# A change to a kernel

A Trainium2 kernel in raw Bass. Each change is traced through the code before it is run; then its result is given, and at the end why.

## The inputs

From the reference program:

~~~python
D_MODEL = 1024
BATCH = 1
SEQ = 256
DEPTH = 2
N_MIXERS = 2
N_A = (DEPTH + 1) // 2
N_B = DEPTH // 2
EPS = 1e-6
A_HEADS = 4
A_DQK = D_MODEL // 8
A_DV = D_MODEL // 4
A_CHUNK = 64
A_TOK = 2 * A_HEADS * A_DQK + 2 * A_HEADS * A_DV + 2 * A_HEADS
B_HEADS = 16
B_KV_HEADS = 2
B_GROUP = B_HEADS // B_KV_HEADS
B_HD = D_MODEL // 16
B_WINDOW = 128
B_BLOCK = 128
B_TOK = (B_HEADS + 2 * B_KV_HEADS) * B_HD
ROT_DIM = B_HD // 4
ROPE_THETA = 500000.0
N_MEM = 256
M_HEADS = 4
M_HD = D_MODEL // 8
M_Q = M_HEADS * M_HD
A_IN = A_TOK + M_Q
B_IN = B_TOK + M_Q
A_OUT = A_HEADS * A_DV + M_Q
B_OUT = B_HEADS * B_HD + M_Q
D_FF = 256 * ((8 * D_MODEL // 3 + 255) // 256)
DEPTH_2 = 1
CHUNK = 64
SSD_EXPAND = 2
SSD_INNER = SSD_EXPAND * D_MODEL
SSD_HEAD_DIM = 64
SSD_HEADS = SSD_INNER // SSD_HEAD_DIM
SSD_GROUPS = 4
SSD_HPG = SSD_HEADS // SSD_GROUPS
SSD_STATE = 128
SSD_CONV = 4
SSD_XBC = SSD_INNER + 2 * SSD_GROUPS * SSD_STATE
SCONV_DIM = D_MODEL
SCONV_K = 3
def setup_inputs(seed=0):
    out = dict(first_inputs(seed))
    for name, value in second_inputs(seed + 1).items():
        if name != "x":
            out[name + "_2"] = value
    return out
def setup_inputs(seed=0):
    import zlib
    import numpy as np
    out = dict(_drawn_inputs(seed))
    spreads = {}
    factors = {'mem_norm_g': 8.0,
     'ffn2_norm_g': 2.892,
     'xa_q_norm_g': 8.0,
     'xa_k_norm_g': 8.0,
     'a_h_norm_g': 3.782,
     'b_q_norm_g': 8.0,
     'b_k_norm_g': 8.0,
     'b_sinks': 200.0,
     'ssd_conv_b_2': 30.692,
     'norm_mix_w_2': 3.495,
     'd_skip_2': 57.0,
     'ssd_norm_w_2': 41.845,
     'norm_ffn_w_2': 5.353}
    for name, (base, spread) in spreads.items():
        noise = np.random.default_rng([zlib.crc32(name.encode()), seed]).standard_normal(out[name].shape)
        drawn = base * np.exp(spread * noise) if base else spread * noise
        out[name] = __import__('jax').numpy.asarray(drawn.astype(out[name].dtype))
    for name, factor in factors.items():
        out[name] = (out[name] * factor).astype(out[name].dtype)
    return out
~~~

## The kernel

This version passes the check below. Parts that the changes do not touch are left out, as marked.

~~~python
from contextlib import ExitStack
import concourse.bass as bass
import numpy as np
from concourse import mybir
F32 = mybir.dt.float32
F32R = mybir.dt.float32r
I32 = mybir.dt.int32
ALU = mybir.AluOpType
ACT = mybir.ActivationFunctionType
AXX = mybir.AxisListType.X
P = 128
T = 256
D = 1024
# ... lines 14 to 16 left out
RING = 3
UNIT = 2048
EPS = 1e-6
# ... lines 20 to 25 left out
SETS = {"lnexp": "natural_log_exp_and_others", "silu": "silu_and_others", "exp": "exp_and_others"}
# ... lines 27 to 34 left out
    def at(self, step):
        return self.known[step] if self.known else 1
def plan_units():
    first, opens = {}, []
    def add(name, pattern):
        first[name] = len(opens)
        opens.extend(c == "g" for c in pattern)
# ... lines 42 to 64 left out
def build(nc, a, out, known=None):
    U, OPENS = plan_units()
    NU = len(OPENS)
    fills = [sum(OPENS[v] for v in range(u + 1) if v % RING == u % RING) for u in range(NU)]
    counts = {e: Count((known or {}).get(e)) for e in ("vec", "act", "pe", "pool", "root")}
    vec, act_, pe_, pool_, root_ = (counts[e] for e in ("vec", "act", "pe", "pool", "root"))
    with ExitStack() as ctx:
        def sb(name, shape, dt=F32):
            return ctx.enter_context(nc.sbuf_tensor(name, shape, dt))
        def sem(name):
            return ctx.enter_context(nc.semaphore(name))
        w_raw = sb("w_raw", [P, RING, UNIT])
        w_hi = sb("w_hi", [P, RING, UNIT], F32R)
        w_lo = sb("w_lo", [P, RING, UNIT], F32R)
# ... lines 79 to 81 left out
        y_hi = sb("y_hi", [P, 16, T], F32R)
        y_lo = sb("y_lo", [P, 16, T], F32R)
# ... lines 84 to 86 left out
        ssq, rn_v, rn_y, rn_t, rcol = norms[:, 0:4], norms[:, 4:6], norms[:, 6:8], norms[:, 8:10], norms[:, 10:12]
        ident = sb("ident", [P, P])
        ones = sb("ones", [P, P])
        cols = sb("cols", [P, 3, P])
# ... lines 91 to 103 left out
        small = sb("small", [P, 64])
# ... lines 105 to 107 left out
        ps = ctx.enter_context(nc.psum_tensor("ps", [P, 8, 512], F32))
        STAT = 7
        def KB(at, size):
# ... lines 111 to 117 stand in the diff
        memin = tiles(KB(24, 8), D)
        fin_gain, x_gain, yout = KB(12, 4), tiles(KB(16, 8), D), tiles(KB(24, 8), D)
        w_landed = [sem(f"w_landed{s}") for s in range(RING)]
        w_rounded = sem("w_rounded")
        w_split = sem("w_split")
        w_used = sem("w_used")
# ... lines 124 to 130 stand in the diff
        fin_loaded = sem("fin_loaded")
        x_new = sem("x_new")
        xh_ready, xl_ready = sem("xh_ready"), sem("xl_ready")
        squared, stat_done = sem("squared"), sem("stat_done")
# ... lines 135 to 140 stand in the diff
        def row_src(w, r, c):
            v = w[bass.ds(r, 512), :].rearrange("(k p) c -> p k c", p=P)[:, :, bass.ds(c, 512)]
# ... lines 143 to 146 left out
        FFNS = [(a["ffn1_w_in"][0], a["ffn1_w_in"][0], FF, a["ffn1_w_out"][0]), (a["ffn2_w_in"][0], a["ffn2_w_in"][0], FF, a["ffn2_w_out"][0]),
                (a["ffn1_w_in"][1], a["ffn1_w_in"][1], FF, a["ffn1_w_out"][1]), (a["ffn2_w_in"][1], a["ffn2_w_in"][1], FF, a["ffn2_w_out"][1]),
                (a["w_gate_2"][0], a["w_up_2"][0], 0, a["w_down_2"][0])]
        def gu_src(f, half, i):
            gate, up, at, _ = FFNS[f]
# ... lines 152 to 156 left out
        vec_rows = []
# ... lines 158 to 176 left out
        vector("b_k", a["b_k_norm_g"], 1)
        vector(tuple(f"sconv_w{k}" for k in range(3)), m128(a["sconv_w_2"][0]), 24)
# ... lines 179 to 185 stand in the diff
        PHASES = [("mem", "mem", None), ("ffn0", "ffn0", None), ("mixa", "mix0", 0.5), ("ffn1", "ffn1", 1.0),
                  ("ffn2", "ffn2", 0.5), ("mixb", "mix1", 0.5), ("ffn3", "ffn3", 1.0), ("ssd", "ssd", 0.5),
                  ("ffn4", "ffn4", 0.5),
                  ("final", "final", 1.0)]
        MIXES = [p[0] for p in PHASES if not p[0].startswith("ffn")]
# ... lines 191 to 203 stand in the diff
            return (4 + (U[{"ssd": "dt"}.get(name, name)] + 2) % RING, STAT)[k // 2 % 2]
        def block_of(n, k):
            return ps[:, turn_bank(n, k), (k % 2) * T:(k % 2) * T + T]
# ... lines 207 to 281 left out
        def bank(u):
            return 4 + u % RING
        def wide(ap, n=2):
            return ap.unsqueeze(1).broadcast_to([ap.shape[0], n, ap.shape[1]])
# ... lines 286 to 312 stand in the diff
                if f == 4:
                    sp.dma_start(fin_gain, a["final_norm_w_2"].partition_broadcast(P)).then_inc(fin_loaded, 16)
                with sp.Fori(0, (NI - 3) // 2) as n:
                    for j in range(2):
                        i, v = 3 + j, u + 8 + 3 * j
                        gate_up(v, 2 * n + i, n)
# ... lines 319 to 325 stand in the diff
                for j in range(2):
                    sp.dma_start(gate_bias[:, j:j + 1], a["a_gate_b"][0][4 * j:4 * j + 4].unsqueeze(1)).then_inc(loaded, 16)
                for dst, src in ((dt_bias, a["dt_bias_2"]), (a_log, a["a_log_2"])):
                    sp.dma_start(dst, src[0].unsqueeze(1)).then_inc(loaded, 16)
                for dst, src in ((sinks[:, :], a["b_sinks"]), (d_all, a["d_skip_2"]), (pos, a["positions"])):
# ... lines 331 to 340 stand in the diff
                                      + [A_TOK, A_TOK + 256] + [2 * D + 256 * k for k in range(4)]):
                    load(U["mixa"] + j, g_src(a["a_w_in"][0], c))
                for j in range(6):
                    load(U["mixa_out"] + j, d_src(a["a_w_out"][0], 256 * j))
# ... lines 345 to 349 left out
            def ssd():
# ... lines 351 to 371 left out
                for j in range(4):
                    load(U["w_o"] + j, d_src(a["w_o_2"][0], 256 * j))
            for name, _, _ in PHASES:
                if name.startswith("ffn"):
# ... lines 376 to 389 stand in the diff
            pool.memset(rows[:, :, :], 0.0).then_inc(pool_done, pool_("rows 0"))
            pool.memset(ones[:, :], 1.0).then_inc(pool_done, pool_("ones"))
            pool.memset(ident[:, :], 0.0).then_inc(pool_done, pool_("ident 0"))
            pool.wait_ge(pool_done, pool_.at("ident 0"))
            pool.affine_select(out=ident[:, :], in_=ident[:, :], compare_op=ALU.not_equal, fill=1.0, base=0,
                               pattern=[[-1, P]], channel_multiplier=1).then_inc(pool_done, pool_("ident"))
            def fill(dst, name, steps):
                pool.memset(dst, 0.0).then_inc(pool_done, pool_(name + " 0"))
# ... lines 398 to 454 left out
        def _(act):
            roots = [0]
# ... lines 457 to 475 stand in the diff
                    act.wait_ge(x_new, 4 * (n - 2) + tt + 3)
                act.activation(sq_out[:, tt], (x if n else memin)[:, tt], ACT.Square, accum_out=ssq[:, tt:tt + 1]).then_inc(squared, 1)
            def norm(n, gain, u):
                round_(u + 1)
                high(n, gain, 0)
                round_(u + 2)
# ... lines 482 to 491 stand in the diff
                act.activation(y, y, ACT.Exp, scale=-0.5).then_inc(rs_act, 1)
            def ffn(f, n, gain):
# ... lines 494 to 542 left out
                    step(u + 8 + 6 * (bodies - 1), NI - 2, 1)
                    step(u + 11 + 6 * (bodies - 1), NI - 1, 0)
# ... lines 545 to 565 stand in the diff
                    evacuated(u + j)
                    q = xq[:, 2 * j:2 * j + 2]
                    act.activation(xsq[:, 2 * j:2 * j + 2], q, ACT.Square).then_inc(act_done, act_(f"{tag} xsq {j}"))
                    act.activation(q, q, ACT.Identity, scale=gain_qk[:, layer:layer + 1]).then_inc(act_done, act_(f"{tag} xq {j}"))
            def mem_exps(tag, p):
                act.wait_ge(vec_done, vec.at(f"{tag} m -max"))
                for h in range(4):
                    for tt in range(2):
                        c = 2 * h + tt
                        act.activation(p[:, c], ps[:, h, tt * T:tt * T + T], ACT.Exp, scale=m_r[:, c:c + 1], bias=m_stat[:, c:c + 1],
                                       accum_out=m_sum[:, c:c + 1]).then_inc(act_done, act_(f"{tag} m exp {c}"))
# ... lines 577 to 634 left out
                def high(j):
                    act.wait_ge(vec_done, vec.at(f"A y {j}"))
                    act.activation(y_hi[:, 2 * j:2 * j + 2], a_h[:, 2 * j:2 * j + 2], ACT.Copy).then_inc(act_done, act_(f"A hi {j}"))
# ... lines 638 to 718 left out
            def ssd(n, gain):
# ... lines 720 to 799 left out
                for j in range(4):
# ... lines 801 to 807 left out
                    for t in range(2):
                        act.activation(tiles(sc_v[:, q])[:, t], tiles(sc_prod[:, q])[:, t], ACT.Identity,
                                       scale=col("sconv_w2", 2 * j + t)).then_inc(act_done, act_(f"S stap {j} {t}"))
# ... lines 811 to 822 left out
            def branch_gate(name, g):
                for tt in range(2):
# ... lines 825 to 827 left out
                    act.activation(s_gate[name, tt][:, 512 * g:512 * g + 512], ps[:, gate_bank(g, tt), :], ACT.Tanh,
                                   scale=r_half[:, tt:tt + 1]).then_inc(act_done, act_(f"S {name} {g} {tt}"))
            def z_square(i):
                act.wait_ge(vec_done, vec.at(f"S yz {i}"))
                act.activation(s_z[i], s_x[:, 2 * i:2 * i + 2], ACT.Square).then_inc(act_done, act_(f"S zsq {i}"))
            def high_tiles(ks):
# ... lines 834 to 840 stand in the diff
                    ffn(int(name[3:]), n, gain)
# ... lines 842 to 856 stand in the diff
            def split(u, i=0):
                if isinstance(i, int) and u + 6 * i >= NU:
                    return
                s = u % RING
# ... lines 861 to 866 stand in the diff
                    dve.wait_ge(xh_ready, 8 * n + (k | 1) + 1)
                    dve.scalar_tensor_tensor(out=xl[:, k], in0=block_of(n, k), scalar=col(gain, k),
                                             in1=xh[:, k].bitcast(F32), op0=ALU.mult,
                                             op1=ALU.subtract).then_inc(xl_ready, 1)
            def add(n, factor, u, j):
                tt, h = quarters(n)[j]
                xc = x[:, tt, 512 * h:512 * h + 512]
                if j < 3:
                    dve.wait_ge(acc_ready, 3 * (n - 2) + j + 1)
                else:
                    dve.wait_ge(w_used, u)
                dve.scalar_tensor_tensor(out=xc, in0=quarter(tt, h), scalar=factor, in1=xc,
                                         op0=ALU.mult, op1=ALU.add).then_inc(x_new, 1)
            def norm(n, gain, factor, u):
# ... lines 881 to 887 left out
            def root(*args, **kw):
                for _ in root_steps(*args, **kw):
                    pass
            def root_steps(result, stat, v, y, t, scale, eps=EPS, name=None):
# ... lines 892 to 904 left out
                dve.wait_ge(rs_vec, 4 * k + 3)
                dve.scalar_tensor_tensor(out=result, in0=t, scalar=1.5, in1=y, op0=ALU.add,
                                         op1=ALU.mult).then_inc(rs_vec, 1)
                dve.wait_ge(rs_vec, 4 * k + 4)
            def token_root(n):
                dve.wait_ge(squared, 2 * n + 2)
# ... lines 911 to 916 stand in the diff
            def evac(dst, u, i=0, scale=1.0, r=None):
                dve.wait_ge(w_used, u + 1 + 6 * i)
                dve.scalar_tensor_tensor(out=dst, in0=tiles(ps[:, bank(u), :]), scalar=scale, in1=wide(rstd[:, :] if r is None else r),
                                         op0=ALU.mult, op1=ALU.mult).then_inc(drained[u % RING], 1)
            def ffn(f, n, gain, factor):
# ... lines 922 to 952 left out
                split(u + 3)
# ... lines 954 to 959 stand in the diff
                    pass
# ... lines 961 to 965 left out
                if peel:
                    step(u + 8 + 6 * (bodies - 1), NI - 2, 1)
# ... lines 968 to 992 stand in the diff
                dve.wait_ge(vec_done, vec.at("M ksum"))
                yield from root_steps(r, KB(44, 4), KB(44, 4), r, KB(52, 4), 1.0 / M_HD)
                dve.tensor_tensor(mem_k[:, :], mem_k[:, :], tiles(r), ALU.mult).then_inc(vec_done, vec("mem_k"))
            def gains():
                for l in range(2):
                    dve.scalar_tensor_tensor(out=gain_qk[:, l:l + 1], in0=col(f"xa_q{l}"), scalar=M_HD ** -0.5,
                                             in1=col(f"xa_k{l}"), op0=ALU.mult, op1=ALU.mult).then_inc(vec_done, vec(f"gain_qk {l}"))
# ... lines 1000 to 1004 left out
            def rope_angles():
# ... lines 1006 to 1011 left out
                for j, shift in ((1, 0.0), (0, 0.25)):
# ... lines 1013 to 1022 left out
                    src = ang
# ... lines 1024 to 1169 left out
                        dve.tensor_tensor(b_s[:, h % 8], ps[:, BANK["S", h], 0:384], window[:, :], ALU.add).then_inc(vec_done, vec(f"B s {h}"))
# ... lines 1171 to 1459 left out
            dve.memset(pair_rows[:, :], 0.0).then_inc(vec_done, vec("pair_rows 0"))
            dve.wait_ge(vec_done, vec.at("pair_rows 0"))
# ... lines 1462 to 1468 stand in the diff
                    ffn(int(name[3:]), n, gain, factor)
                elif name != "final":
# ... lines 1471 to 1497 stand in the diff
            def block_passes(dst, wsl, w_at, xh, xl, start, stop, inc=None):
                s = wsl
                hi, lo = w_hi[:, s, w_at:w_at + P], w_lo[:, s, w_at:w_at + P]
                pe.matmul(dst, hi, xh, start=start, stop=False, skip_group_check=True)
# ... lines 1502 to 1509 stand in the diff
            def g_unit(u, i=0, X=None, kt0=0, offs=(0, P), into=None, norm=None, opens=True, ready=None):
                s, b = u % RING, 4 + (u if into is None else into) % RING
                xh, xl = X or (xg_hi, xg_lo)
                pe.wait_ge(w_split, u + 1 + 6 * i)
                if opens and fills[u] > 1:
                    pe.wait_ge(drained[s], fills[u] - 1 + 2 * i)
                order = [(n, off, k) for n, off in enumerate(offs) for k in range(8)]
                if norm is not None:
                    order = [(n, off, k) for h in range(2) for n, off in enumerate(offs) for k in range(4 * h, 4 * h + 4)]
                for n, off, k in order:
                    if norm is not None and n == 0:
                        if k == 4:
                            turn(norm, 2)
                            turn(norm, 3)
                        pe.wait_ge(xl_ready, 8 * norm + k + 1)
                    if ready and n == 0:
                        ready(k)
# ... lines 1527 to 1532 stand in the diff
                for tt in range(2):
                    if first is not None:
                        pe.wait_ge(ffn_h, first + tt)
                    for k in range(4):
                        kt = 4 * half_ + k
                        if norm is not None and tt == 0:
                            pe.wait_ge(xl_ready, 8 * norm + kt + 1)
                        tok = slice(tt * P, tt * P + P)
# ... lines 1541 to 1547 left out
            def row_unit(u, banks, X, kt0, start, stop):
                s = u % RING
                pe.wait_ge(w_split, u + 1)
                for tt in range(2):
                    tok = slice(tt * P, tt * P + P)
                    for k in range(4):
                        last = row_passes(ps[:, banks[tt], :], X[0][:, kt0 + k, tok], X[1][:, kt0 + k, tok], s, 512 * k, start and k == 0, stop and k == 3)
                last.then_inc(w_used, 1)
            def d_unit(u, it=0, Y=None, y0=0, start=False, norm=None, hidden=None):
                s = u % RING
                yh, yl = Y or (y_hi, y_lo)
# ... lines 1559 to 1564 stand in the diff
                    if norm is not None and j < 3:
                        last.then_inc(acc_ready, 1)
                    if norm is not None and norm < len(PHASES) - 1 and j in (1, 2):
# ... lines 1568 to 1570 left out
                last.then_inc(w_used, 1)
            def turn(n, j):
                tt, h = QUARTERS[j]
# ... lines 1574 to 1580 stand in the diff
                pe.wait_ge(rs_vec, root_.at(f"norm {n}") + 3)
                for tt in range(2):
                    last = pe.matmul(ps[:, STAT, tt * P:tt * P + P], rcol[:, tt:tt + 1].broadcast_to([P, P]), ident[:, :], start=True, stop=True)
                last.then_inc(stat_done, 1)
            def ffn(f, n):
# ... lines 1586 to 1588 left out
                        evacuated(v)
# ... lines 1590 to 1595 stand in the diff
                    for fb in range(2):
                        for tt in range(2):
                            last = pe.transpose(ps[:, 6, fb * T + tt * P:fb * T + tt * P + P], h_s[:, tt, fb * P:fb * P + P], ident[:, :])
# ... lines 1599 to 1602 left out
                for i in (1, 2):
# ... lines 1604 to 1607 left out
                    if f == 0 and i == 1:
                        pe.wait_ge(act_done, act_.at("M v 1"))
                        pe.wait_ge(vec_done, vec.at("M ksum"))
# ... lines 1611 to 1615 left out
                        down(u + 10 + 3 * j, 2 * b + 2 + j, j, b, hidden=lambda: hidden(2 * b + 3 + j))
# ... lines 1617 to 1641 stand in the diff
                        evacuated(u + k // 2)
                        last = pe.transpose(ps[:, 2 + mt, k * P:k * P + P], tiles(KB(32, 4))[:, k, mt * P:mt * P + P], ident[:, :])
                last.then_inc(pe_done, pe_("M v"))
            def evacuated(u):
                pe.wait_ge(drained[u % RING], fills[u])
# ... lines 1647 to 1862 left out
            def ssd(n):
# ... lines 1864 to 1971 left out
                for j in range(4):
                    out_unit(j)
# ... lines 1974 to 1985 stand in the diff
                    ffn(int(name[3:]), n)
                elif name != "final":
                    {"mem": mem, "mixa": mixa, "mixb": mixb, "ssd": ssd}[name](n)
# ... lines 1989 to 1994 left out
def kernel(**inputs):
# ... lines 1996 to 2004 left out
    _, marks = program(None)
    nc, _ = program(marks)
    return run_bass_kernel_spmd(nc, [arrays], core_ids=[0]).results[0]["out_0_dram"]
~~~

## The check

Each version is built for the chip and then run in the instruction-level simulator with its race detector on. The run must end, and the outputs must be finite and agree with the reference within bounds. A version can fail by a data race, a semaphore race, a deadlock, NaN or inf, wrong values, a read of memory that it has not written, or a refusal by the build. The simulator fills memory that was never written with NaN and refuses most reads of bytes that still belong to an earlier tile.

## Change 1, to the kernel above

~~~diff
--- before.py
+++ after.py
@@ -111,7 +111,7 @@
             return scr[:, int(at * 256):int((at + size) * 256)]
         def tiles(ap, n=T):
             return ap.rearrange("p (k t) -> p k t", t=n)
-        rows = tiles(KB(44, 1.5), P)
+        rows, early = tiles(KB(12, 1.5), P), KB(13.5, 0.5)[0:24]
         pos = KB(39, 1).bitcast(I32)
         sq_out = tiles(KB(0, 8), D)
         gate_s, h_s = tiles(KB(8, 2)), tiles(KB(10, 2))
@@ -124,7 +124,8 @@
         drained = [sem(f"drained{b}") for b in range(RING)]
         loaded = sem("loaded")
         gain_loaded = sem("gain_loaded")
-        x_loaded, mem_loaded = sem("x_loaded"), sem("mem_loaded")
+        x_loaded, mem_loaded = sem("x_loaded"), [sem(f"mem_loaded{q}") for q in range(4)]
+        piece_landed = {(u, j): sem(f"piece_landed{u}{j}") for u, n in ((0, 4), (1, 2)) for j in range(n)}
         stored = sem("stored")
         acc_ready = sem("acc_ready")
         turned = sem("turned")
@@ -135,6 +136,9 @@
         rs_vec, rs_act = sem("rs_vec"), sem("rs_act")
         ffn_gu, ffn_silu, ffn_h, ffn_ht, ffn_hh, ffn_hl = (sem(n) for n in ("ffn_gu", "ffn_silu", "ffn_h", "ffn_ht", "ffn_hh", "ffn_hl"))
         vec_done, act_done, pe_done, pool_done = (sem(n) for n in ("vec_done", "act_done", "pe_done", "pool_done"))
+        def g_pieces(w, c):
+            v = w.rearrange("(k p) c -> p k c", p=P)[:, :, bass.ds(c, 256)]
+            return tuple(v[:, 2 * q:2 * q + 2] for q in range(4))
         def g_src(w, c):
             v = w.rearrange("(k p) c -> p k c", p=P)[:, :, bass.ds(c, 256)]
             return v[:, 0:4], v[:, 4:8]
@@ -179,7 +183,8 @@
         vector(tuple(f"conv_w{k}" for k in range(4)), m128(a["ssd_conv_w_2"][0]), 96, 1)
         vector("conv_b", r128(a["ssd_conv_b_2"][0]), 24, 1)
         vector("ssd_norm", r128(a["ssd_norm_w_2"][0]), 16, 2)
-        N_SMALL = sum(P // v[1].shape[1] for v in vec_rows[1:]) + 8
+        N_SMALL = sum(P // v[1].shape[1] for v in vec_rows[2:]) + 8
+        N_EARLY = 24
         def col(name, k=0):
             tile, at = GAIN[name]
             return cols[:, tile, at + k:at + k + 1]
@@ -191,13 +196,15 @@
         LAST = ([p[0] for p in PHASES if p[0].startswith("ffn")] or [""])[-1]
         norm_of = {p[0]: (n, p[1], p[2]) for n, p in enumerate(PHASES)}
         QUARTERS = ((0, 0), (1, 0), (0, 1), (1, 1))
+        FINAL = ((0, 0, 512), (0, 512, 512), (1, 0, 512), (1, 512, 256), (1, 768, 256))
+        fin_sum, fin_b, fin_v, fin_y, fin_t = (small[:, 8 * k:8 * k + 8] for k in range(5))
         def quarters(n):
             return QUARTERS if n < len(PHASES) - 1 else ((0, 0), (0, 1), (1, 0), (1, 1))
         def quarter(tt, half):
             return ps[:, 2 * half + tt, :]
         def turn_bank(n, k):
             name = PHASES[n][0]
-            if n == 1:
+            if n < 2:
                 return k // 2
             if name.startswith("ffn"):
                 return 6 + k // 2 % 2
@@ -286,27 +293,27 @@
         block = ctx.enter_context(nc.Block())
         @block.sync
         def _(sp):
-            sp.dma_start(memin, a["mem"][0].rearrange("(k p) d -> p k d", p=P)).then_inc(mem_loaded, 16)
-            sp.wait_ge(pool_done, pool_.at("rows 0"))
-            sp.dma_start(rows[0:8, 0, :], vec_rows[0][1]).then_inc(gain_loaded, 16)
             def load(u, src, i=0, split_cols=False):
                 if isinstance(i, int) and u + 6 * i >= NU:
                     return
                 if u >= RING:
                     sp.wait_ge(w_split, u - RING + 1 + 6 * i)
                 raw = w_raw[:, u % RING, :]
+                width = UNIT // len(src)
                 for j, part in enumerate(src):
                     if split_cols:
                         dst = raw.rearrange("p (k c) -> p k c", k=4)[:, :, 256 * j:256 * j + 256]
                     else:
-                        dst = raw[:, 1024 * j:1024 * j + 1024].rearrange("p (k c) -> p k c", k=part.shape[1])
-                    sp.dma_start(dst, part).then_inc(w_landed[u % RING], 16)
+                        dst = raw[:, width * j:width * j + width].rearrange("p (k c) -> p k c", k=part.shape[1])
+                    sp.dma_start(dst, part).then_inc(piece_landed[u, j] if u < 2 else w_landed[u % RING], 16)
             def ffn(f):
                 u = U[f"ffn{f}"]
                 def gate_up(v, i, n=0):
                     for half in range(2):
                         load(v + half, gu_src(f, half, i), n, split_cols=True)
                 gate_up(u, 0)
+                if f == 0:
+                    small_inputs()
                 for i in (1, 2):
                     gate_up(u + 3 * i - 1, i)
                     load(u + 3 * i + 1, down_src(f, i - 1))
@@ -319,7 +326,8 @@
                         load(v + 2, down_src(f, 2 * n + i - 1), n)
                 load(u + 3 * NI - 1, down_src(f, NI - 1))
             def small_inputs():
-                for at, ap, n, tile in vec_rows[1:]:
+                sp.wait_ge(pool_done, pool_.at("rows 0"))
+                for at, ap, n, tile in vec_rows[2:]:
                     w = ap.shape[1]
                     for c in range(0, P, w):
                         sp.dma_start(rows[at:at + n, tile, c:c + w], ap).then_inc(loaded, 16)
@@ -331,10 +339,10 @@
                     sp.dma_start(dst, src[0].partition_broadcast(P)).then_inc(loaded, 16)
                 sp.dma_start(inv_freq[:, :], a["inv_freq"]).then_inc(loaded, 16)
             def mem():
-                for j in range(3):
+                load(U["mem"], g_pieces(a["mem_w_kv"], 0))
+                for j in (1, 2):
                     load(U["mem"] + j, g_src(a["mem_w_kv"], 256 * j))
                 sp.dma_start(x[:, :, :], a["x"][0].rearrange("(k p) d -> p k d", p=P)).then_inc(x_loaded, 16)
-                small_inputs()
                 load(U["mem"] + 3, g_src(a["mem_w_kv"], 768))
             def mixa():
                 for j, c in enumerate([A_GATES] + [256 * k for k in range(12)][:4] + [D + 256 * k for k in range(4)]
@@ -376,14 +384,15 @@
                     ffn(int(name[3:]))
                 elif name != "final":
                     {"mem": mem, "mixa": mixa, "mixb": mixb, "ssd": ssd}[name]()
-            for tt in range(2):
-                for h in range(2):
-                    if h:
-                        sp.wait_ge(vec_done, vec.at(f"out {tt}"))
-                    else:
-                        sp.wait_ge(act_done, act_.at(f"out {tt}"))
-                    f = slice(512 * h, 512 * h + 512)
-                    sp.dma_start(out[0][tt * P:tt * P + P, f], yout[:, tt, f]).then_inc(stored, 16)
+            def store(tt, h):
+                f = slice(512 * h, 512 * h + 512)
+                sp.dma_start(out[0][tt * P:tt * P + P, f], yout[:, tt, f]).then_inc(stored, 16)
+            sp.wait_ge(vec_done, vec.at("out 0 1"))
+            store(0, 1)
+            sp.wait_ge(act_done, act_.at("out 0 0"))
+            store(0, 0)
+            sp.wait_ge(vec_done, vec.at("out 1 1"))
+            store(1, 1)
             sp.wait_ge(stored, 64)
         @block.gpsimd
         def _(pool):
@@ -457,19 +466,28 @@
             def round_(u, i=0):
                 if isinstance(i, int) and u + 6 * i >= NU:
                     return
-                act.wait_ge(w_landed[u % RING], 32 * (u // RING + 1) + 64 * i)
+                act.wait_ge(w_landed[u % RING], 32 * (u // RING + (u % RING == 2)) + 64 * i)
                 if u >= RING:
                     act.wait_ge(w_used, u - RING + 1 + 6 * i)
                 act.activation(w_hi[:, u % RING, :], w_raw[:, u % RING, :], ACT.Copy).then_inc(w_rounded, 1)
+            def round_piece(u, j, n):
+                act.wait_ge(piece_landed[u, j], 16)
+                c = slice(UNIT // n * j, UNIT // n * (j + 1))
+                done = act.activation(w_hi[:, u, c], w_raw[:, u, c], ACT.Copy)
+                if j == n - 1:
+                    done.then_inc(w_rounded, 1)
+                else:
+                    done.then_inc(act_done, act_(f"M round {u} {j}"))
             def evacuated(u, i=0):
                 act.wait_ge(drained[u % RING], fills[u] + 2 * i)
             def high(n, gain, half_):
                 for k in range(4 * half_, 4 * half_ + 4):
-                    act.wait_ge(turned, 2 * n + half_ + 1)
+                    act.wait_ge(turned, 2 * n + half_ - 1)
                     act.activation(normed_of(n)[0][:, k], block_of(n, k), ACT.Identity, scale=col(gain, k)).then_inc(xh_ready, 1)
             def square(n, tt):
                 if n == 0:
-                    act.wait_ge(mem_loaded, 16)
+                    for q in range(4):
+                        act.wait_ge(mem_loaded[q], 16)
                 elif n == 1:
                     act.wait_ge(x_loaded, 16)
                 else:
@@ -482,10 +500,11 @@
                 square(n, 0)
                 high(n, gain, 1)
                 square(n, 1)
-            def root(y, v):
+            def root(y, v, load=True):
                 k = roots[0]
                 roots[0] += 1
-                act.preload_act_table_set(SETS["lnexp"])
+                if load:
+                    act.preload_act_table_set(SETS["lnexp"])
                 act.wait_ge(rs_vec, 4 * k + 1)
                 act.activation(y, v, ACT.Ln).then_inc(rs_act, 1)
                 act.wait_ge(rs_act, 2 * k + 1)
@@ -545,21 +564,25 @@
             def mem(n, gain):
                 u = U["mem"]
                 act.wait_ge(vec_done, vec.at("mem gain"))
-                high(n, gain, 0)
-                round_(u + 1)
-                high(n, gain, 1)
+                for q in range(4):
+                    for k in (2 * q, 2 * q + 1):
+                        act.wait_ge(pe_done, pe_.at(f"M turn {q}"))
+                        act.activation(y_hi[:, k], block_of(n, k), ACT.Identity, scale=col(gain, k)).then_inc(xh_ready, 1)
+                    round_piece(u, q, 4)
+                for j in range(2):
+                    round_piece(u + 1, j, 2)
                 for tt in range(2):
                     square(n, tt)
+                root(rn_y, rn_v, load=False)
                 round_(u + 2)
-                root(rn_y, rn_v)
-                round_(u + 3)
-                for half_ in range(2):
-                    high(n + 1, PHASES[1][1], half_)
                 for j in range(2):
                     evacuated(u + j)
                     act.activation(tiles(KB(40 + 2 * j, 2)), mem_k[:, 2 * j:2 * j + 2],
                                    ACT.Square).then_inc(act_done, act_(f"M sq {j}"))
+                round_(u + 3)
                 round_(u + 4)
+                for half_ in range(2):
+                    high(n + 1, PHASES[1][1], half_)
                 round_(u + 5)
             def query_squares(tag, u, xq, xsq, layer):
                 for j in range(2):
@@ -834,7 +857,13 @@
                 for k in ks:
                     act.wait_ge(vec_done, vec.at(f"S yn {k}"))
                     act.activation(y_hi[:, k], s_x[:, k], ACT.Copy).then_inc(act_done, act_(f"S hi {k}"))
-            round_(0)
+            for q in range(4):
+                c = slice(256 * q, 256 * q + 256)
+                act.dma_start(memin[:, :, c], a["mem"][0].rearrange("(k p) d -> p k d", p=P)[:, :, c]).then_inc(mem_loaded[q], 16)
+                if q == 0:
+                    for at, ap, m, _ in vec_rows[0:2]:
+                        act.dma_start(early[at:at + m], ap).then_inc(gain_loaded, 16)
+            act.preload_act_table_set(SETS["lnexp"])
             for name, gain, _ in PHASES:
                 n = norm_of[name][0]
                 if name.startswith("ffn"):
@@ -842,15 +871,31 @@
                 elif name != "final":
                     {"mem": mem, "mixa": mixa, "mixb": mixb, "ssd": ssd}[name](n, gain)
             n = norm_of["final"][0]
-            for tt in range(2):
-                for h in range(2):
-                    j = 2 * tt + h
-                    act.wait_ge(x_new, 4 * (n - 2) + j + 1)
-                    act.activation(sq_out[:, tt, 512 * h:512 * h + 512], x[:, tt, 512 * h:512 * h + 512], ACT.Square, accum_out=ssq[:, j:j + 1]).then_inc(squared, 1)
-                root(rn_y[:, tt:tt + 1], rn_v[:, tt:tt + 1])
-                act.wait_ge(rs_vec, 4 * roots[0])
+            act.preload_act_table_set(SETS["lnexp"])
+            def sum_square(k):
+                tt, c, w = FINAL[k]
+                act.wait_ge(x_new, 4 * (n - 2) + k + 1)
+                act.activation(sq_out[:, tt, c:c + w], x[:, tt, c:c + w], ACT.Square, accum_out=fin_sum[:, k:k + 1]).then_inc(act_done, act_(f"F sq {k}"))
+            def seed(tt, k):
+                act.wait_ge(vec_done, vec.at(f"F b {tt}"))
+                act.wait_ge(act_done, act_.at(f"F sq {k}"))
+                act.activation(fin_y[:, tt:tt + 1], fin_sum[:, k:k + 1], ACT.Ln, scale=1.0 / D, bias=fin_b[:, tt:tt + 1]).then_inc(act_done, act_(f"F ln {tt}"))
+                act.wait_ge(act_done, act_.at(f"F ln {tt}"))
+                act.activation(fin_y[:, tt:tt + 1], fin_y[:, tt:tt + 1], ACT.Exp, scale=-0.5).then_inc(act_done, act_(f"F y {tt}"))
+            def output(tt):
+                act.wait_ge(vec_done, vec.at(f"F r {tt}"))
                 act.wait_ge(vec_done, vec.at(f"x gain {tt}"))
-                act.activation(yout[:, tt, 0:512], x_gain[:, tt, 0:512], ACT.Identity, scale=rcol[:, tt:tt + 1]).then_inc(act_done, act_(f"out {tt}"))
+                act.activation(yout[:, tt, 0:512], x_gain[:, tt, 0:512], ACT.Identity, scale=rcol[:, tt:tt + 1]).then_inc(act_done, act_(f"out {tt} 0"))
+            sum_square(0)
+            sum_square(1)
+            seed(0, 1)
+            for k in (2, 3, 4):
+                sum_square(k)
+            seed(1, 4)
+            output(0)
+            output(1)
+            act.wait_ge(act_done, act_.at("out 1 0"))
+            act.dma_start(out[0][P:, 0:512], yout[:, 1, 0:512]).then_inc(stored, 16)
         @block.vector
         def _(dve):
             roots = [0]
@@ -861,6 +906,17 @@
                 dve.wait_ge(w_rounded, u + 1 + 6 * i)
                 dve.tensor_tensor(w_lo[:, s, :], w_raw[:, s, :], w_hi[:, s, :].bitcast(F32),
                                   ALU.subtract).then_inc(w_split, 1)
+            def split_piece(u, j, n):
+                if j == n - 1:
+                    dve.wait_ge(w_rounded, u + 1)
+                else:
+                    dve.wait_ge(act_done, act_.at(f"M round {u} {j}"))
+                c = slice(UNIT // n * j, UNIT // n * (j + 1))
+                done = dve.tensor_tensor(w_lo[:, u, c], w_raw[:, u, c], w_hi[:, u, c].bitcast(F32), ALU.subtract)
+                if j == n - 1:
+                    done.then_inc(w_split, 1)
+                else:
+                    done.then_inc(vec_done, vec(f"M split {u} {j}"))
             def low(n, gain, half_):
                 xh, xl = normed_of(n)
                 for k in range(4 * half_, 4 * half_ + 4):
@@ -911,6 +967,8 @@
                 root(rcol, ssq[:, 0:2], rn_v, rn_y, rn_t, 1.0 / D, name=f"norm {n}")
             def token_row(n):
                 token_root(n)
+                row_copy(n)
+            def row_copy(n):
                 dve.wait_ge(stat_done, MIXES.index(PHASES[n][0]) + 1)
                 dve.tensor_copy(rstd[:, :], ps[:, STAT, 0:T]).then_inc(vec_done, vec(f"rstd {n}"))
                 dve.wait_ge(vec_done, vec.at(f"rstd {n}"))
@@ -954,6 +1012,10 @@
                 step(u + 2, 1, 1, more=f == 1, first=True)
                 if f == 0:
                     next(extra)
+                    dve.wait_ge(pe_done, pe_.at("vectors"))
+                    dve.tensor_copy(cols[:, 0, N_EARLY:], ps[:, STAT, N_EARLY:P]).then_inc(vec_done, vec("cols 0"))
+                    dve.tensor_copy(cols[:, 1:, :], ps[:, STAT, P:3 * P].rearrange("p (a b) -> p a b", a=2)).then_inc(vec_done, vec("cols"))
+                    dve.wait_ge(vec_done, vec.at("cols"))
                     gains()
                 step(u + 5, 2, 0, more=True)
                 for _ in extra:
@@ -968,25 +1030,27 @@
                     step(u + 11 + 6 * (bodies - 1), NI - 1, 0)
             def mem(n, gain, factor):
                 u = U["mem"]
-                split(u)
-                low(n, gain, 0)
-                split(u + 1)
-                low(n, gain, 1)
+                for q in range(4):
+                    for k in (2 * q, 2 * q + 1):
+                        dve.wait_ge(xh_ready, 2 * q + 2)
+                        dve.scalar_tensor_tensor(out=y_lo[:, k], in0=block_of(n, k), scalar=col(gain, k), in1=y_hi[:, k].bitcast(F32),
+                                                 op0=ALU.mult, op1=ALU.subtract).then_inc(xl_ready, 1)
+                    split_piece(u, q, 4)
+                for j in range(2):
+                    split_piece(u + 1, j, 2)
+                token_root(n)
                 split(u + 2)
-                dve.wait_ge(pe_done, pe_.at("vectors"))
-                dve.tensor_copy(cols[:, 0, 8:], ps[:, 3, 8:P]).then_inc(vec_done, vec("cols 0"))
-                dve.tensor_copy(cols[:, 1:, :], ps[:, 3, P:3 * P].rearrange("p (a b) -> p a b", a=2)).then_inc(vec_done, vec("cols"))
-                token_row(n)
+                row_copy(n)
                 evac(mem_k[:, 0:2], u)
                 evac(mem_k[:, 2:4], u + 1)
                 split(u + 3)
+                evac(tiles(KB(32, 2)), u + 2)
+                split(u + 4)
                 for half_ in range(2):
                     low(n + 1, PHASES[1][1], half_)
-                evac(tiles(KB(32, 2)), u + 2)
-                split(u + 4)
+                evac(tiles(KB(34, 2)), u + 3)
                 dve.wait_ge(pe_done, pe_.at("M ksum"))
                 dve.tensor_copy(KB(44, 4), ps[:, 0:2, :].rearrange("p a b -> p (a b)")).then_inc(vec_done, vec("M ksum"))
-                evac(tiles(KB(34, 2)), u + 3)
                 split(u + 5)
             def mem_keys():
                 r = KB(48, 4)
@@ -1462,7 +1526,7 @@
             for j in range(2):
                 dve.memset(pair_rows[64 * j:64 * j + 64, 16 + j:17 + j], 1.0).then_inc(vec_done, vec(f"pair_rows {j + 1}"))
             dve.wait_ge(pe_done, pe_.at("mem gain"))
-            dve.tensor_copy(cols[:, 0, 0:8], ps[:, STAT, 0:8]).then_inc(vec_done, vec("mem gain"))
+            dve.tensor_copy(cols[:, 0, 0:N_EARLY], ps[:, STAT, 0:N_EARLY]).then_inc(vec_done, vec("mem gain"))
             for name, gain, factor in PHASES:
                 n = norm_of[name][0]
                 if name.startswith("ffn"):
@@ -1471,27 +1535,63 @@
                     {"mem": mem, "mixa": mixa, "mixb": mixb, "ssd": ssd}[name](n, gain, factor)
             n, gain, factor = norm_of["final"]
             dve.wait_ge(fin_loaded, 16)
-            def final_root(tt):
-                c = slice(tt, tt + 1)
-                dve.wait_ge(squared, 2 * n + 2 * tt + 2)
-                dve.tensor_tensor(ssq[:, c], ssq[:, 2 * tt:2 * tt + 1], ssq[:, 2 * tt + 1:2 * tt + 2], ALU.add).then_inc(vec_done, vec(f"ssq {tt}"))
-                dve.wait_ge(vec_done, vec.at(f"ssq {tt}"))
-                root(rcol[:, c], ssq[:, c], rn_v[:, c], rn_y[:, c], rn_t[:, c], 1.0 / D)
+            dve.tensor_scalar(fin_gain, fin_gain, -0.5, None, ALU.mult).then_inc(vec_done, vec("F gain"))
+            def final_add(k):
+                tt, c, w = FINAL[k]
+                if k < 4:
+                    dve.wait_ge(acc_ready, 3 * (n - 2) + k + 1)
+                else:
+                    dve.wait_ge(vec_done, vec.at("F partial"))
+                    dve.wait_ge(w_used, NU)
+                xc = x[:, tt, c:c + w]
+                dve.scalar_tensor_tensor(out=xc, in0=quarter(tt, c // 512)[:, 0:w] if k < 4 else ps[:, STAT, 0:256], scalar=factor, in1=xc,
+                                         op0=ALU.mult, op1=ALU.add).then_inc(x_new, 1)
             def gained(tt):
+                dve.wait_ge(vec_done, vec.at("F gain"))
                 dve.wait_ge(x_new, 4 * (n - 2) + 2 * tt + 1)
                 dve.tensor_tensor(x_gain[:, tt, 0:512], x[:, tt, 0:512], fin_gain[:, 0:512], ALU.mult).then_inc(vec_done, vec(f"x gain {tt}"))
+            def one(ap, tt):
+                return ap[:, tt:tt + 1]
+            def refine(tt):
+                dve.wait_ge(act_done, act_.at(f"F y {tt}"))
+                dve.wait_ge(vec_done, vec.at(f"F v {tt}"))
+                dve.tensor_scalar(one(fin_t, tt), one(fin_y, tt), one(fin_y, tt), one(fin_v, tt), ALU.mult, ALU.mult).then_inc(vec_done, vec(f"F t {tt}"))
+                dve.wait_ge(vec_done, vec.at(f"F t {tt}"))
+                dve.scalar_tensor_tensor(out=one(rcol, tt), in0=one(fin_t, tt), scalar=-3.0, in1=one(fin_y, tt), op0=ALU.add,
+                                         op1=ALU.mult).then_inc(vec_done, vec(f"F r {tt}"))
+                dve.wait_ge(vec_done, vec.at(f"F r {tt}"))
+            def last_sum(tt, k):
+                dve.wait_ge(act_done, act_.at(f"F sq {k}"))
+                dve.wait_ge(vec_done, vec.at(f"F b {tt}"))
+                dve.scalar_tensor_tensor(out=one(fin_v, tt), in0=one(fin_sum, k), scalar=1.0 / D, in1=one(fin_b, tt), op0=ALU.mult,
+                                         op1=ALU.add).then_inc(vec_done, vec(f"F v {tt}"))
             def output(tt):
                 dve.scalar_tensor_tensor(out=yout[:, tt, 512:], in0=x[:, tt, 512:], scalar=rcol[:, tt:tt + 1], in1=fin_gain[:, 512:],
-                                         op0=ALU.mult, op1=ALU.mult).then_inc(vec_done, vec(f"out {tt}"))
-            add(n, factor, NU, 0)
-            add(n, factor, NU, 1)
+                                         op0=ALU.mult, op1=ALU.mult).then_inc(vec_done, vec(f"out {tt} 1"))
+            dve.wait_ge(w_used, NU - 1)
+            xc = x[:, 1, 768:]
+            dve.scalar_tensor_tensor(out=xc, in0=quarter(1, 1)[:, 256:], scalar=factor, in1=xc, op0=ALU.mult,
+                                     op1=ALU.add).then_inc(vec_done, vec("F partial"))
+            final_add(0)
             gained(0)
-            final_root(0)
-            add(n, factor, NU, 2)
-            add(n, factor, NU, 3)
+            final_add(1)
+            dve.wait_ge(act_done, act_.at("F sq 0"))
+            dve.tensor_scalar(one(fin_b, 0), one(fin_sum, 0), 1.0 / D, EPS, ALU.mult, ALU.add).then_inc(vec_done, vec("F b 0"))
+            last_sum(0, 1)
+            final_add(2)
+            refine(0)
+            final_add(3)
+            final_add(4)
+            dve.wait_ge(act_done, act_.at("F sq 2"))
+            dve.tensor_scalar(one(fin_t, 2), one(fin_sum, 2), 1.0 / D, EPS, ALU.mult, ALU.add).then_inc(vec_done, vec("F part"))
+            dve.wait_ge(act_done, act_.at("F sq 3"))
+            dve.wait_ge(vec_done, vec.at("F part"))
+            dve.scalar_tensor_tensor(out=one(fin_b, 1), in0=one(fin_sum, 3), scalar=1.0 / D, in1=one(fin_t, 2), op0=ALU.mult,
+                                     op1=ALU.add).then_inc(vec_done, vec("F b 1"))
             gained(1)
             output(0)
-            final_root(1)
+            last_sum(1, 4)
+            refine(1)
             output(1)
         @block.tensor
         def _(pe):
@@ -1502,8 +1602,8 @@
                 pe.matmul(dst, hi, xl, start=False, stop=False, skip_group_check=True)
                 last = pe.matmul(dst, lo, xh, start=False, stop=stop, skip_group_check=True)
                 return last
-            def row_passes(dst, xh, xl, s, at, start, stop):
-                hi, lo = w_hi[:, s, at:at + 512], w_lo[:, s, at:at + 512]
+            def row_passes(dst, xh, xl, s, at, start, stop, width=512):
+                hi, lo = w_hi[:, s, at:at + width], w_lo[:, s, at:at + width]
                 pe.matmul(dst, xh, hi, start=start, stop=False, skip_group_check=True)
                 pe.matmul(dst, xh, lo, start=False, stop=False, skip_group_check=True)
                 return pe.matmul(dst, xl, hi, start=False, stop=stop, skip_group_check=True)
@@ -1527,6 +1627,27 @@
                     last = block_passes(ps[:, b, n * T:n * T + T], s, k * 256 + off, xh[:, kt0 + k],
                                         xl[:, kt0 + k], opens and n == 0 and k == 0, k == 7)
                 last.then_inc(w_used, 1)
+            def mem_unit(u, n, start=None):
+                for j in range(n):
+                    if start:
+                        start(j)
+                    if j == n - 1:
+                        pe.wait_ge(w_split, u + 1)
+                    else:
+                        pe.wait_ge(vec_done, vec.at(f"M split {u} {j}"))
+                    for half_, off in enumerate((0, P)):
+                        for k in range(8 // n * j, 8 // n * (j + 1)):
+                            if start:
+                                pe.wait_ge(xl_ready, k + 1)
+                            last = block_passes(ps[:, bank(u), half_ * T:half_ * T + T], u, k * 256 + off, y_hi[:, k], y_lo[:, k],
+                                                half_ == 0 and k == 0, k == 7)
+                last.then_inc(w_used, 1)
+            def mem_turn_in(q):
+                pe.wait_ge(mem_loaded[q], 16)
+                for k in (2 * q, 2 * q + 1):
+                    for tt in range(2):
+                        last = pe.transpose(block_of(0, k)[:, tt * P:tt * P + P], memin[:, tt, k * P:k * P + P], ident[:, :])
+                last.then_inc(pe_done, pe_(f"M turn {q}"))
             def gate_up(u, half_, it=0, norm=None, first=None):
                 s = u % RING
                 pe.wait_ge(w_split, u + 1 + 6 * it)
@@ -1559,6 +1680,15 @@
                 pe.wait_ge(w_split, u + 1 + 6 * it)
                 for j, (tt, h) in enumerate(quarters(norm or 0)):
                     tok = slice(tt * P, tt * P + P)
+                    if j == 3 and norm == len(PHASES) - 1:
+                        pe.wait_ge(vec_done, vec.at("F partial"))
+                        for c, dst in ((0, quarter(tt, h)[:, 0:256]), (256, ps[:, STAT, 0:256])):
+                            for k in range(2):
+                                last = row_passes(dst, yh[:, y0 + k, tok], yl[:, y0 + k, tok], s, k * D + 512 * h + c,
+                                                  c == 256 and k == 0, k == 1, width=256)
+                            if c == 0:
+                                last.then_inc(acc_ready, 1)
+                        continue
                     for k in range(2):
                         last = row_passes(quarter(tt, h), yh[:, y0 + k, tok], yl[:, y0 + k, tok], s, k * D + 512 * h,
                                           start and k == 0, k == 1)
@@ -1574,7 +1704,7 @@
                 if n > 1:
                     pe.wait_ge(x_new, 4 * (n - 2) + j + 1)
                 for k in range(4 * h, 4 * h + 4):
-                    last = pe.transpose(block_of(n, k)[:, tt * P:tt * P + P], (x if n else memin)[:, tt, k * P:k * P + P], ident[:, :])
+                    last = pe.transpose(block_of(n, k)[:, tt * P:tt * P + P], x[:, tt, k * P:k * P + P], ident[:, :])
                 if tt:
                     last.then_inc(turned, 1)
             def token_row(n):
@@ -1590,6 +1720,10 @@
                 gate_up(u, 0, norm=n)
                 if f == 0:
                     mem_values(u - 2)
+                    pe.wait_ge(loaded, 16 * N_SMALL)
+                    for tile in range(3):
+                        last = pe.transpose(ps[:, STAT, tile * P:tile * P + P], rows[:, tile, :], ident[:, :])
+                    last.then_inc(pe_done, pe_("vectors"))
                 gate_up(u + 1, 1, norm=n)
                 def hidden(i):
                     pe.wait_ge(ffn_h, 2 * (NI * nth[f] + i) + 2)
@@ -1617,25 +1751,20 @@
                 down(u + 3 * NI - 1, NI - 1, 0, norm=n + 1)
             def mem(n):
                 u = U["mem"]
-                g_unit(u, X=(y_hi, y_lo), norm=n)
-                pe.wait_ge(loaded, 16 * N_SMALL)
-                for tile in range(3):
-                    last = pe.transpose(ps[:, 3, tile * P:tile * P + P], rows[:, tile, :], ident[:, :])
-                last.then_inc(pe_done, pe_("vectors"))
-                g_unit(u + 1, X=(y_hi, y_lo))
+                mem_unit(u, 4, start=lambda q: q < 3 and mem_turn_in(q + 1))
+                mem_unit(u + 1, 2)
                 token_row(n)
+                g_unit(u + 2, X=(y_hi, y_lo))
                 pe.wait_ge(x_loaded, 16)
-                pe.wait_ge(vec_done, vec.at("cols"))
                 for j in range(4):
                     turn(n + 1, j)
-                g_unit(u + 2, X=(y_hi, y_lo))
+                g_unit(u + 3, X=(y_hi, y_lo))
                 pe.wait_ge(xl_ready, 8 * n + 16)
                 for h in range(4):
                     pe.wait_ge(act_done, act_.at(f"M sq {h // 2}"))
                     last = pe.matmul(ps[:, h // 2, (h % 2) * T:(h % 2) * T + T], ones[:, :], tiles(KB(40, 4))[:, h],
                                      start=True, stop=True)
                 last.then_inc(pe_done, pe_("M ksum"))
-                g_unit(u + 3, X=(y_hi, y_lo))
             def mem_values(u):
                 for mt in range(2):
                     for k in range(4):
@@ -1974,12 +2103,9 @@
                     if j == 0:
                         merged_turn(1)
             pe.wait_ge(pool_done, pool_.at("ident"))
-            pe.wait_ge(gain_loaded, 16)
-            pe.transpose(ps[:, STAT, 0:8], rows[0:8, 0, :], ident[0:8, 0:8]).then_inc(pe_done, pe_("mem gain"))
-            pe.wait_ge(mem_loaded, 16)
-            pe.wait_ge(vec_done, vec.at("mem gain"))
-            for j in range(2):
-                turn(0, j)
+            mem_turn_in(0)
+            pe.wait_ge(gain_loaded, 32)
+            pe.transpose(ps[:, STAT, 0:N_EARLY], early, ident[0:N_EARLY, 0:N_EARLY]).then_inc(pe_done, pe_("mem gain"))
             for name, _, _ in PHASES:
                 n = norm_of[name][0]
                 if name.startswith("ffn"):
~~~

### Trace

1. The diff in order.
 - `rows` moves to KB(12,1.5); new `early` at KB(13.5,0.5), 24 partitions.
 - `mem_loaded` becomes four semaphores; six `piece_landed` are added.
 - `g_pieces` is added; `N_SMALL` counts `vec_rows[2:]`; `N_EARLY` = 24.
 - `FINAL` and `fin_*` columns in `small`; `turn_bank` covers n<2.
 - SP: the memory loads leave, `load` gets a width and pieces, `small_inputs` moves into ffn0, stores are reordered.
 - ACT: new `round_` count, `round_piece`, a `turned` threshold, mem by pieces, a rewritten final.
 - DVE: `split_piece`, mem order, `cols` in ffn0, a rewritten final.
 - PE: `mem_unit`, `mem_turn_in`, split j == 3 in `d_unit`, "vectors" in ffn0 on bank 7.

2. Scratch: do `rows` and `early` overlap each other or live data? `rows` is 3 × 128 floats, KB 12 to 13.5; `early` is 13.5 to 14. `gate_s` and `h_s` end at KB 12, `sq_out` at 8, and mem uses 24 to 56. `fin_gain` (12 to 16) is loaded at f == 4, long after. `rows` leaves KB 44 because "M ksum" now precedes its reading. Other users of KB 12 during ffn0 would be in left-out lines; no printed line shows one.

3. Does everything in `early` get written? Two DMAs fill `early[at:at + m]` and PE waits `gain_loaded` 32. Their row counts lie in left-out lines; the old code's `rows[0:8, 0, :]` gives 8 for the first, and a two-layer ffn1 gain at 128 per row gives 16, which meets 24. The transpose is [24,128] to [128,24] with a 24×24 identity. Tile 0's rows below 24 stay zero by memset and are not copied (`cols[:, 0, N_EARLY:]`).

4. Weight counts. `load` for unit 0 has four parts, width 512: k pairs of 256 columns. Unit 1 has two parts of 1024. `w_landed[0]` and `[1]` start at unit 3 and 4: `u // RING + (u % RING == 2)` gives 1 for u = 2, 1 for 3 and 4, 2 for 5. Each is 32 per load on its slot. A loop trip adds six units, two per slot, 64, so the formula holds. `w_rounded` and `w_split` still rise once per unit, on the last piece.

5. `turned`: phase 0 no longer increments it. Phase 1 needs 1 and 2, `2 * n + half_ - 1`; the final one used, n = 8, needs 15 and 16 of 2 × 8. This agrees. `xh_ready` and `xl_ready` still get eight in phase 0.

6. mem on PE: start(0) turns pair 1 into bank 1, then waits "M split 0 0" and `xl_ready` 1, 2. start(1), start(2) fill banks 2, 3; start(3) does nothing. Pair 0 was turned before the gain transpose, so `pe_done` order is turn 0, gain, turn 1. `block_of(0,k)` is bank k//2, so ACT, DVE and PE meet only after `pe_done` and `xh_ready` 2q+2. Accumulation in bank 4: only half 0, k = 0 starts. By the Trainium skill's PSUM page that clears the whole bank's bits, so half 1's k = 0 overwrites; later pieces add. No second start reopens it.

7. Can mem lock up? ACT finishes pieces, squares, then the root with DVE's `token_root`, before `round_(u + 2)`. DVE splits unit 2, then waits `stat_done`, which PE gives after unit 1. Evacuating 0 and 1 frees ACT's "M sq". PE unit 2 needs split 3, given before `row_copy`. `round_(3)`, `round_(4)` need `w_used` 1, 2. Unit 3 needs `drained[0]` 1 and split 4; then `xl_ready` 16, given by `low(1)` before DVE waits `w_used` 4. SP's unit 5 needs split 3 only. The order runs through.

8. Turns of phase 1 overwrite banks 0 to 3: PE already waited `xl_ready` 8 in unit 0, and DVE's lows follow ACT's highs, so all readers are done. "M ksum" overwrites banks 0 and 1 after `xl_ready` 16.

9. Bank 7: gain copy, then `token_row`, then "vectors". ACT's `wait "mem gain"` feeds `xh_ready`, DVE, and so `rs_vec`, before PE rewrites. `row_copy` completes at DVE's wait on "rstd", ahead of the evac whose `drained[0]` unit 3 awaits, so "vectors" cannot overtake it. Could gate_up hold bank 7 meanwhile? Its output lines are left out; `ps[:, 6...]` takes the transposes, 0 to 3 the quarters, and the per-`tt` wait suggests one bank each elsewhere.

10. PE lost its wait on "cols". Later column readers: ACT's `high(2)` waits `turned`, which waits `x_new`, from DVE after `dve.wait_ge(vec_done, vec.at("cols"))`. `gains` follows that wait directly. `high(1)` uses the ffn0 gain, inside the early copy. `loaded` is waited for by PE with 16·`N_SMALL`, the DMAs after the two removed, plus 8: 2 + 2 + 3 + 1. Other users of `pos` or biases are unseen.

11. Table set: the preload of "lnexp" before mem replaces the root's load; nothing printed between changes the set. Copy, Square and Identity are used under it; the skill's ScalarE page says cheap functions fill every set.

12. Final PE unit: j = 0 to 2 write banks 0, 2, 1. "F partial" waits `w_used` NU−1 and reads bank 3's upper half; PE's j == 3 waits for it. Columns 0:256 add on bank 3 and give the fourth `acc_ready` (22 to 25 over 21 = 3 × 7); columns 256:512 start afresh in bank 7 and close with `w_used` NU. Piece 4 adds bank 7 to x after "F partial". Each contribution is counted once. Does PE's bank 7 writing meet DVE reading bank 3 for piece 3? Different banks.

13. Final arithmetic: `fin_t` = y·y·v; `rcol` = (t − 3)·y; gain carries −0.5, so the product is 0.5·y·(3 − y²v), the Newton step. For token tile 1, EPS enters once in "F part", then sums 3 and 4 are added. `x_new` reaches 28 + k + 1 for pieces k = 0 to 4; `gained(1)` waits 31, piece 2. DVE's own read of x in `output(1)` follows "F sq 3" and "F sq 4", which followed `x_new`.

14. Final order: ACT awaits "F b 0", then squares 2 to 4, then "F b 1". DVE gives "F b 0" after "F sq 0", adds 2, awaits "F y 0" (no need of later adds), adds 3 and 4, awaits "F sq 3", gives "F b 1". No cycle. Three SP stores and one ACT store reach 64; each follows its writer's mark.

15. Nothing certain or likely fails. The riskiest new access is "vectors" in bank 7 amid ffn0, closed on the row side by unit 3's wait on `drained[0]` and on the reader side by the wait on "vectors". Residual doubt rests on left-out scratch and bank uses. The forecast is a pass.

Verdict before the run: it passes the check (chance of passing: 82 in 100).

### Result

The version passed the check. It also gave the right result on a Trainium2 chip.

## Why change 1 passed

A near version failed with a data race:

~~~text
PsumBankConflict: PSUM bank conflict (core 0): DVE READ(ps) and the earlier Activation READ(ps) both use PSUM bank 0, partitions 0-31, and nothing orders them: the earlier instruction is Activation instruction #8 and engine DVE is only synchronized with Activation instructions through #7.
Prior Instruction I-1228 : ACT Activation wait:S[pe_done]>=1 out=[dt.float32r@y_hi_set+256:[[4096, 128], [1, 256]]] in=[dt.float32@ps_set+256:[[4096, 128], [1, 256]], 0, dt.float32@cols_set+1:[[384, 128], [1, 1]], 0] func=ActivationFunctionType.Identity  update:S[xh_ready]++1
[cut]
~~~

From that version to this one:

~~~diff
--- before.py
+++ after.py
@@ -1033,5 +1033,5 @@
                 for q in range(4):
                     for k in (2 * q, 2 * q + 1):
-                        dve.wait_ge(xh_ready, k + 1)
+                        dve.wait_ge(xh_ready, 2 * q + 2)
                         dve.scalar_tensor_tensor(out=y_lo[:, k], in0=block_of(n, k), scalar=col(gain, k), in1=y_hi[:, k].bitcast(F32),
                                                  op0=ALU.mult, op1=ALU.subtract).then_inc(xl_ready, 1)
~~~

The easiest place to break is the first mem phase, where `turn_bank` puts two blocks in one bank: for n = 0, k = 0 and k = 1 both give bank 0, at column 0 and column 256. ACT reads both blocks in `high`-like order, and DVE reads them again for `y_lo`. The line `dve.wait_ge(xh_ready, 2 * q + 2)` makes DVE wait until ACT has finished both reads of pair q: 2, 4, 6, 8.

The near version has `dve.wait_ge(xh_ready, k + 1)`. For k = 0 that is met after ACT's first read, so DVE may read bank 0 while ACT still reads k = 1. The message fits: the ACT instruction I-1228 reads `ps_set+256` with `cols_set+1` and writes `y_hi_set+256`, which is k = 1. DVE is synchronized only through #7, and #8 is the unordered one. The message as cut here does not print the DVE instruction; it must be the k = 0 one, since the k = 1 read waits for `xh_ready` 2, which #8 itself gives.

The deciding rule is in the message and in the Trainium skill's PSUM page: two engines must not access one bank and quadrant at once, a ScalarE read with a VectorE read included, whatever the columns. PE's side is ordered by "M turn" and `xl_ready`.

The trace in hindsight. The forecast was right. Step 6 decided it: it put the two blocks of a pair in bank k//2 and named `xh_ready` 2q+2 as what separates ACT and DVE, though it did not spell out the read-against-read conflict. Recounted: `turned` 15 and 16, `acc_ready` 22 to 25, `gained(1)` at 31, `stored` 64, and eight small loads all agree.

Steps 2, 3, 9, 10 and 11 leaned on left-out lines, step 3 on a guess of 16 rows for the second gain and step 9 on what the ffn wait "suggests". The pass settles for the checker that no scratch or bank 7 conflict arises there, and the chip run gave right values. Step 15 named the bank 7 access as riskiest; the near version's fault lay instead in the pair wait.

To carry over. When a change makes two engines read PSUM blocks in pipelined pairs, map each block to its bank and check that the second engine's wait counts all of the first engine's reads of that bank that nothing else orders, not only the block it needs; reads against reads collide too.
